# A change to a kernel

A Trainium2 kernel in raw Bass. Each change is traced through the code before it is run; then its result is given, and at the end why.

## The inputs

From the reference program:

~~~python
D_MODEL = 1024
BATCH = 1
SEQ = 512
DEPTH = 2
DEC_BATCH = 8
DEC_SEQ = 4
PAST_LEN = 1024
PAGE_SIZE = 128
M_HEADS = 4
M_HEAD_DIM = D_MODEL // 8
M_WIDTH = M_HEADS * M_HEAD_DIM
CONV_WIDTH = 4
M_CHUNK = 64
A_HEAD_DIM = 64
A_HEADS = (D_MODEL // 2) // A_HEAD_DIM
A_KV_HEADS = A_HEADS // 2
A_GROUP = A_HEADS // A_KV_HEADS
A_WIDTH = A_HEADS * A_HEAD_DIM
A_KV_WIDTH = A_KV_HEADS * A_HEAD_DIM
IDX_HEADS = 8
IDX_DIM = 64
TOPK_MAX = 256
Q_BLOCK = 128
ROPE_THETA = 10000.0
D_FF = ((8 * D_MODEL // 3 + 255) // 256) * 256
NORM_EPS = 1e-6
PROJ_SPLITS = (M_WIDTH, M_WIDTH, M_WIDTH, M_WIDTH, M_HEADS, M_HEADS,
               A_WIDTH, A_KV_WIDTH, A_KV_WIDTH, IDX_HEADS * IDX_DIM, IDX_DIM, IDX_HEADS)
D_IN = sum(PROJ_SPLITS)
MIX_WIDTH = M_WIDTH + A_WIDTH
kernel_name = "hybrid_mlstm_dsa_decoder_step"
_drawn_inputs = setup_inputs
def setup_inputs(seed: int = 0) -> dict:
    key = jax.random.key(seed)
    ks = jax.random.split(key, 24)
    n_pages = PAST_LEN // PAGE_SIZE
    n_used = DEC_BATCH * n_pages
    n_pool = n_used + n_used // 4
    def nrm(k, shape, scale=1.0):
        return scale * jax.random.normal(k, shape, jnp.float32)
    page_table = jax.random.permutation(ks[5], n_pool)[:n_used].reshape(DEC_BATCH, n_pages).astype(jnp.int32)
    b_gate = jnp.concatenate([nrm(ks[13], (DEPTH, M_HEADS), 0.1),
                              3.0 + nrm(ks[14], (DEPTH, M_HEADS), 0.5)], axis=-1)
    return {
        "x_prompt": nrm(ks[0], (BATCH, SEQ, D_MODEL)),
        "x_sample": nrm(ks[1], (DEC_BATCH, DEC_SEQ, D_MODEL)),
        "cache_k": nrm(ks[2], (DEPTH, n_pool, PAGE_SIZE, A_KV_HEADS, A_HEAD_DIM)),
        "cache_v": nrm(ks[3], (DEPTH, n_pool, PAGE_SIZE, A_KV_HEADS, A_HEAD_DIM)),
        "cache_kidx": nrm(ks[4], (DEPTH, n_pool, PAGE_SIZE, IDX_DIM)),
        "page_table": page_table,
        "state_C": nrm(ks[6], (DEPTH, DEC_BATCH, M_HEADS, M_HEAD_DIM, M_HEAD_DIM), 0.1),
        "state_n": nrm(ks[7], (DEPTH, DEC_BATCH, M_HEADS, M_HEAD_DIM), 0.1),
        "state_m": nrm(ks[8], (DEPTH, DEC_BATCH, M_HEADS)),
        "state_conv": nrm(ks[9], (DEPTH, DEC_BATCH, CONV_WIDTH - 1, 2 * M_WIDTH)),
        "g_mix": 1.0 + nrm(ks[10], (DEPTH, D_MODEL), 0.1),
        "w_in": nrm(ks[11], (DEPTH, D_MODEL, D_IN), D_MODEL ** -0.5),
        "conv_w": nrm(ks[12], (DEPTH, CONV_WIDTH, 2 * M_WIDTH), CONV_WIDTH ** -0.5),
        "b_gate": b_gate,
        "g_mout": 1.0 + nrm(ks[15], (DEPTH, M_WIDTH), 0.1),
        "g_q": 1.0 + nrm(ks[16], (DEPTH, A_HEAD_DIM), 0.1),
        "g_k": 1.0 + nrm(ks[17], (DEPTH, A_HEAD_DIM), 0.1),
        "w_out": nrm(ks[18], (DEPTH, MIX_WIDTH, D_MODEL), MIX_WIDTH ** -0.5),
        "g_ffn": 1.0 + nrm(ks[19], (DEPTH, D_MODEL), 0.1),
        "w_gate_up": nrm(ks[20], (DEPTH, D_MODEL, 2 * D_FF), D_MODEL ** -0.5),
        "w_down": nrm(ks[21], (DEPTH, D_FF, D_MODEL), D_FF ** -0.5),
    }
def setup_inputs(seed=0):
    import zlib
    import numpy as np
    out = dict(_drawn_inputs(seed))
    spreads = {}
    factors = {'g_q': 2.869}
    for name, (base, spread) in spreads.items():
        noise = np.random.default_rng([zlib.crc32(name.encode()), seed]).standard_normal(out[name].shape)
        drawn = base * np.exp(spread * noise) if base else spread * noise
        out[name] = __import__('jax').numpy.asarray(drawn.astype(out[name].dtype))
    for name, factor in factors.items():
        out[name] = (out[name] * factor).astype(out[name].dtype)
    return out
~~~

## The kernel

This version passes the check below. Parts that the changes do not touch are left out, as marked.

~~~python
from contextlib import ExitStack
import concourse.bass as bass
from concourse import mybir
F32 = mybir.dt.float32
I32 = mybir.dt.int32
ACT = mybir.ActivationFunctionType
ALU = mybir.AluOpType
AX = mybir.AxisListType
P = 128
D = 1024
KT = D // P
SEQ = 512
DB, DT = 8, 4
NS = DB * DT
T = SEQ + NS
HALF = T // 2
DEPTH = 2
PAGE = 128
PAGES = 8
PAST = PAGE * PAGES
POOL = DB * PAGES * 5 // 4
MH = 4
KVH, QH, IH, HD = 4, 8, 8, 64
# ... lines 24 to 28 left out
KEYS = PAST + NS
# ... lines 30 to 33 left out
SLABS = ([("small", 0, 80)]
# ... lines 35 to 43 left out
def slots_before(i):
    return sum(SLOTS[kind] for kind, _, _ in SLABS[:i])
STORES = 2 + DB + 1 + 2
CONST = [("ident", P), ("ones", P), ("cos", 160), ("sin", 160), ("bcm", NS), ("blk", DB), ("rep", 2 * P),
# ... lines 48 to 53 left out
def build(nc, A, O):
    ctx = ExitStack()
    with ctx:
        def sb(name, cols, rows=P, dt=F32):
            return ctx.enter_context(nc.sbuf_tensor(name, [rows, cols], dt))
        layer_semaphores = []
        def sem(name, layer=True):
            s = ctx.enter_context(nc.semaphore(name))
            if layer:
                layer_semaphores.append(s)
            return s
        s_kpage_in0 = sem("kpage_in0")
        s_kpage_in1 = sem("kpage_in1")
        s_kpage_in2 = sem("kpage_in2")
        s_kpage_in3 = sem("kpage_in3")
        s_vpage_in0 = sem("vpage_in0")
# ... lines 70 to 75 stand in the diff
        s_out_done = sem("out_done")
        s_kipage_in0 = sem("kipage_in0")
        s_kipage_in1 = sem("kipage_in1")
        s_gate_in = sem("gate_in")
        s_g_in = sem("g_in")
# ... lines 81 to 96 left out
        s_kt_turned = sem("kt_turned")
        s_s_pv = sem("s_pv")
# ... lines 99 to 152 left out
        s_s_log = sem("s_log")
        s_kt_copied = sem("kt_copied")
        s_s_neg = sem("s_neg")
        s_s_exp = sem("s_exp")
        s_s_pt = sem("s_pt")
        s_s_ptc = sem("s_ptc")
# ... lines 159 to 189 left out
        s_sample_mask = sem("sample_mask")
        s_s_logits = sem("s_logits")
        s_s_norm = sem("s_norm")
        s_mix_ready = sem("mix_ready")
        s_dve_chain = sem("dve_chain")
# ... lines 195 to 203 left out
        ring = sb("ring", 2 * 4096)
        proj = sb("proj", 13860)
        rawr = sb("rawr", 3 * 571)
        cq = sb("cq", KT * T)
        qk2 = sb("qk2", 4096)
        kiT = sb("kiT", SEQ)
        pen = sb("pen", 3 * SEQ)
        R4 = sb("R4", 4224)
        pen_s = sb("pen_s", KEYS, NS)
# ... lines 213 to 223 left out
        pages = sb("pages", DB * PAGES, 1, I32)
        psum = ctx.enter_context(nc.psum_tensor("psum", [P, 8 * 512], F32))
        def ps(bank, n=1):
            return psum[:, 512 * bank:512 * (bank + n)]
        def const(name, rows=P):
            a, n = CAT[name]
            return con[0:rows, a:a + n]
        ident, ones = const("ident"), const("ones")
        xv = x[:, :].rearrange("p (k t) -> p k t", k=KT)
        xnv = xn[:, :].rearrange("p (k t) -> p k t", k=KT)
        cqv = cq[:, :].rearrange("p (k t) -> p k t", k=KT)
        g80 = proj[:, 0:400].rearrange("p (t c) -> p t c", t=5)
        qi = proj[:, 400:3600].rearrange("p (t h d) -> p t h d", t=5, h=10)
        qk = proj[:, 3600:7440].rearrange("p (t h d) -> p t h d", t=5, h=12)
        va = proj[:, 7440:8720].rearrange("p (t c) -> p t c", t=5)
        mv = proj[:, 8720:11300].rearrange("p (t h c) -> p t h c", t=5, h=MH)
        mo = proj[:, 11300:13860].rearrange("p (t c) -> p t c", t=5)
        hid = proj[:, 0:FT * T].rearrange("p (f t) -> p f t", f=FT)
        htok = proj[:, 400:2960].rearrange("p (t h d) -> p t h d", t=5, h=MH)
        kw = xn[:, 0:2560].rearrange("p (t h d) -> p t h d", t=5, h=MH)
        raw = [rawr[:, 571 * m:571 * m + 571] if m < 3 else R4[:, 1369 + 571 * (m - 3):1369 + 571 * (m - 2)] for m in range(8)]
        qiT = qk2[:, 0:2048].rearrange("p (g t) -> p g t", g=4)
        kiTb = qk2[0:HD, 2048:4096].rearrange("p (s c) -> p s c", s=2)
        c0 = qk2[:, :].rearrange("p (b h d) -> p b h d", b=DB, h=MH)
        qT = qk2[:, 0:2048].rearrange("p (g t) -> p g t", g=4)
        kT2 = qk2[:, 2048:4096].rearrange("p (g t) -> p g t", g=4)
        penv = pen[:, :].rearrange("p (j s) -> p j s", j=3)
        gr = cq[0:MH, 0:7 * T].rearrange("p (r t) -> p r t", r=7)
        rm, ra = pen[0:MH, 0:T], pen[0:MH, T:2 * T]
        relu_p = R4[:, 0:1024].rearrange("p (s c) -> p s c", s=2)
        relu_s = R4[:, 0:2 * KEYS].rearrange("p (g c) -> p g c", g=2)
        ki_pages = R4[:, 2400:3424].rearrange("p (s g d) -> p s g d", s=2, g=PAGES)
        wx = R4[0:NS, 3500:3756]
        sd = R4[:, 0:2048].rearrange("p (s t) -> p s t", s=4)
        dtmp = R4[:, 2048:3072].rearrange("p (s t) -> p s t", s=2)
        ct = R4[:, 3072:4096].rearrange("p (s t) -> p s t", s=2)
        kmask = (R4[0:NS, 2048:3072], R4[0:NS, 1024:2048])
# ... lines 261 to 269 left out
        c_end, n_end = R4[:, 3072:3584], R4[0:1, 3584:4096]
# ... lines 271 to 274 left out
        a_score = proj[:, 400:1936].rearrange("p (s c) -> p s c", s=3)
        a_pt = proj[:, 1936:2960].rearrange("p (s c) -> p s c", s=2)
        atok = proj[:, 2960:3472]
        a_neg = small[:, 328:336]
        a_sum = small[:, 336:352].rearrange("p (s h) -> p s h", s=2)
        s_max = small[:, 352:355]
# ... lines 281 to 289 stand in the diff
        mrow = tiny[0:MH, 46:55]
# ... lines 291 to 305 stand in the diff
            kind, _, n = SLABS[i]
            base = 4096 * (i % 2)
            nk = FT if kind == "down" else KT
            cols = 512 if kind == "ffn" else n
            return ring[:, base:base + nk * cols].rearrange("p (k n) -> p k n", k=nk)
# ... lines 311 to 313 left out
        def sync_layer(block, l):
            @block.sync
            def _(sp):
# ... lines 317 to 322 left out
                sp.dma_start(R4[0:24, 3072:4096], A["state_conv"][lay, :, :, :].rearrange("a b j c -> (a b j) c")).then_inc(s_vec_in, 16)
                def load_slab(i):
                    kind, c, n = SLABS[i]
                    sem = s_slab_in_even if i % 2 == 0 else s_slab_in_odd
                    dst = slab_view(i)
                    if i >= 2:
                        sp.wait_ge(s_out_done, slots_before(i - 1))
                    if kind == "small":
                        for a, b, c in ((0, 8, MI), (8, 80, IK)):
                            sp.dma_start(dst[:, :, a:b], w_in[:, :, c:c + b - a].rearrange("a (k p) n -> p (a k) n", p=P)).then_inc(sem, 16)
                    elif kind == "ffn":
                        for a, c in ((0, c), (256, DFF + c)):
                            sp.dma_start(dst[:, :, a:a + 256], w_gu[:, :, c:c + 256].rearrange("a (k p) n -> p (a k) n", p=P)).then_inc(sem, 16)
                    else:
                        w = {"tok": w_in, "conv": w_in, "out": w_out, "down": w_down}[kind]
                        sp.dma_start(dst, w[:, :, c:c + n].rearrange("a (k p) n -> p (a k) n", p=P)).then_inc(sem, 16)
                def page(i):
                    return bass.ds(l * POOL + sp.value_load(pages[0:1, i:i + 1], min_val=0, max_val=POOL - 1), 1)
                def load_index_keys(b):
                    for g in range(PAGES):
                        src = A["cache_kidx"][page(b * PAGES + g), :, :].rearrange("a p d -> p (a d)")
# ... lines 344 to 371 left out
                sp.dma_start(O["v_p"][lay, 0, :, :, :].rearrange("a (t p) h d -> p (a t) (h d)", p=P), va[:, 0:4, :]).then_inc(s_kv_stored, 16)
                sp.dma_start(O["v_s"][lay, :, :, :, :].rearrange("a b t h d -> (a b t) (h d)"), va[0:NS, 4, :]).then_inc(s_kv_stored, 16)
# ... lines 374 to 378 left out
                sp.dma_start(O["m_s"][lay, :, :].rearrange("a b h -> h (a b)"), mrow[:, 1:9], allow_slow_non_contiguous=True).then_inc(s_kv_stored, 16)
                sp.wait_ge(s_out_done, OUT0)
                sp.dma_start(nrow, A["state_n"][lay, :, :, :].rearrange("a b h d -> (a b) (h d)")).then_inc(s_n0_in, 16)
                def load_pages(b, names):
# ... lines 383 to 389 stand in the diff
                sp.wait_ge(s_tail_copied, 1)
                sp.dma_start(O["conv_p"][lay, 0, :, :].rearrange("a j c -> (a j) c"), tail_rows[0:3, :]).then_inc(s_stored, 16)
                sp.dma_start(O["conv_s"][lay, :, :, :].rearrange("a b j c -> (a b j) c"), tail_rows[3:27, :]).then_inc(s_stored, 16)
                load_both(0)
# ... lines 394 to 403 left out
                sp.wait_ge(s_kv_stored, 16 * 8)
                sp.wait_ge(s_hn_ready, 1)
                load_both(2)
                load_both(3)
# ... lines 408 to 422 stand in the diff
        def pool_layer(block, l):
            @block.gpsimd
            def _(pool):
                pool.memset(mv[:, 0:4, :, P:P + 1], 1.0)
# ... lines 427 to 440 left out
                def mask_keys(h):
                    pool.tensor_tensor(kmask[h % 2].rearrange("p (b d) -> p b d", b=DB), kw[0:NS, 4, h, :].unsqueeze(1).broadcast_to([NS, DB, P]),
                                       const("blk", NS).unsqueeze(2).broadcast_to([NS, DB, P]), ALU.mult).then_inc(s_kmask_ready, 1)
# ... lines 444 to 460 left out
        def act_layer(block, l):
            @block.scalar
            def _(act):
                chain = [0]
                def step(ins):
                    chain[0] += 1
                    ins.then_inc(s_act_chain, 1)
                    act.wait_ge(s_act_chain, chain[0])
                def norm(squares, summed, rstd_ready, out):
# ... lines 470 to 474 left out
                    step(act.activation(out, ps(4, 2).rearrange("p (h t) -> p h t", h=2)[:, :, 0:HALF], ACT.Ln,
                                        bias=eps[:, :], scale=1.0 / D))
                    act.activation(out, out, ACT.Exp, scale=-0.5).then_inc(rstd_ready, 1)
# ... lines 478 to 480 left out
                def token_slab(n, parts):
                    for i in range(3):
                        src = slot(n + i).rearrange("p (t c) -> p t c", t=2)
                        for c, m, dst in parts:
                            if i < 2:
                                ins = act.activation(dst[:, 2 * i:2 * i + 2], like(src[:, :, c:c + m], dst, 1), ACT.Copy)
                            else:
                                ins = act.activation(dst[0:NS, 4], like(src[0:NS, 0, c:c + m], dst, 0), ACT.Copy)
                        ins.then_inc(s_out_free, 1)
                def like(src, dst, free):
                    if len(dst.shape) == 3:
                        return src
                    if free:
                        return src.rearrange("p t (h d) -> p t h d", h=dst.shape[2])
                    return src.rearrange("p (h d) -> p h d", h=dst.shape[2])
                def token_group(n, i, m, dst, func):
                    src = slot(n + i).rearrange("p (t c) -> p t c", t=2)
                    if i < 2:
                        ins = act.activation(dst[:, 2 * i:2 * i + 2], like(src[:, :, 0:m], dst, 1), func)
                    else:
                        ins = act.activation(dst[0:NS, 4], like(src[0:NS, 0, 0:m], dst, 0), func)
# ... lines 502 to 505 left out
                rstd = R4[:, 0:T].rearrange("p (h t) -> p h t", h=2)
                norm(s_sq1, s_sum1, s_rstd1, rstd)
                src = slot(0)[:, 0:400].rearrange("p (t c) -> p t c", t=5)
                act.activation(g80[:, 0:4, :], src[:, 0:4, :], ACT.Copy)
                act.activation(g80[0:NS, 4, :], src[0:NS, 4, :], ACT.Copy).then_inc(s_out_free, 1)
# ... lines 511 to 514 left out
                step(act.activation(gr[:, 2, :], gr[:, 2, :], ACT.Exp, scale=-1.0))
                act.activation(gr[:, 2, :], gr[:, 2, :], ACT.Ln, bias=1.0).then_inc(s_gate_log, 1)
                act.wait_ge(s_gate_rows_ready, 1)
                act.activation(gr[:, 4, :], gr[:, 6, :], ACT.Exp, scale=-1.0)
                act.activation(gr[:, 5, 0:SEQ], gr[:, 0, 0:SEQ], ACT.Exp, bias=negM[:, SEQ - 1:SEQ])
                act.activation(gr[:, 5, SEQ:T], gr[:, 5, SEQ:T], ACT.Exp)
                act.activation(winter, winter, ACT.Exp).then_inc(s_gate_exps, 1)
                for i in range(5):
                    act.wait_ge(s_idx_turned, i + 1)
                    act.activation(qiT[:, i, :] if i < 4 else kiT[:, :], ps(4 + i % 2), ACT.Copy).then_inc(s_idx_copied, 1)
                act.wait_ge(s_idx_turned, 6)
                act.activation(qiTs.rearrange("p b (h t) -> p h b t", h=IH),
                               ps(6)[0:HD, 0:256].rearrange("p (h b t) -> p h b t", h=IH, b=DB), ACT.Copy)
                act.activation(kiTs, ps(6)[0:HD, 256:288], ACT.Copy)
                act.activation(wS, ps(7)[:, 0:64].rearrange("p (g c) -> p g c", g=2), ACT.Copy).then_inc(s_idx_copied, 1)
                token_slab(7, [(0, 256, qk[:, :, 8:12, :]), (256, 256, va)])
                for n in range(3 * IH):
# ... lines 532 to 535 left out
                    act.activation(relu_p[:, n % 2, 0:(j + 1) * P], ps(4 + n % 2)[:, 0:(j + 1) * P], ACT.Relu,
                                   scale=HD ** -0.5).then_inc(s_relu_done, 1)
                for u in range(10):
                    if u < DB:
                        b = u
                        for hf in range(2):
                            act.wait_ge(s_kiturn, 2 * b + hf + 1)
                            if b >= 2:
                                act.wait_ge(s_sdots, 2 * (b - 2) + hf + 1)
                            act.activation(kiTb[:, b % 2, 512 * hf:512 * hf + 512], ps(6 + hf)[0:HD, :], ACT.Copy).then_inc(s_kicopy, 1)
                    if u % 5 in (1, 3, 4):
                        if u < 5:
                            token_group(10, u // 2, 512, mv[:, :, :, 0:P], ACT.Copy)
                        else:
                            token_group(13, (u - 5) // 2, 512, mo, ACT.Sigmoid)
                    if u in (3, 7):
# ... lines 552 to 554 left out
                        act.activation(relu_s[:, u // 4, 0:PAST], ps(4, 2), ACT.Relu, scale=HD ** -0.5).then_inc(s_srelu, 1)
                act.wait_ge(s_snew, 1)
                act.activation(relu_s[:, :, PAST:KEYS], ps(6)[:, 0:64].rearrange("p (g c) -> p g c", g=2), ACT.Relu,
                               scale=HD ** -0.5).then_inc(s_srelu, 1)
                act.wait_ge(s_qk_sums, 1)
                for rows, t in ((P, slice(0, 4)), (NS, slice(4, 5))):
                    step(act.activation(small_ss[0:rows, t, :], small_ss[0:rows, t, :], ACT.Ln, bias=eps[0:rows, :], scale=1.0 / HD))
                    ins = act.activation(small_ss[0:rows, t, :], small_ss[0:rows, t, :], ACT.Exp, scale=-0.5)
                ins.then_inc(s_qk_rstd, 1)
                for m in range(8):
# ... lines 565 to 570 left out
                    act.activation(r_[:, 3:3 + HALF], src[:, 0, 0:HALF], ACT.Copy)
                    act.activation(r_[:, 3 + HALF:3 + SEQ], src[:, 1, 0:SEQ - HALF], ACT.Copy)
                    act.activation(r_[:, 3 + SEQ:571].rearrange("p (b c) -> p b c", b=DB)[:, :, 3:7],
                                   src[:, 1, SEQ - HALF:HALF].rearrange("p (b c) -> p b c", b=DB), ACT.Copy).then_inc(s_out_free, 1)
# ... lines 575 to 579 left out
                act.activation(tail_rows, ps(0, 2)[0:27, :], ACT.Copy).then_inc(s_tail_copied, 1)
                for g in range(8):
# ... lines 582 to 584 left out
                    act.activation(ct[:, g % 2, :], ps(g % 2), ACT.Copy).then_inc(s_c0_copied, 1)
                act.wait_ge(s_s_dt, 1)
                act.activation(sds.rearrange("p h t -> p (h t)"), sds.rearrange("p h t -> p (h t)"), ACT.Exp).then_inc(s_s_de, 1)
                for n in range(4 * MH):
                    act.wait_ge(s_dtmp_ready, n + 1)
                    d = dtmp[:, n % 2, P * (n % 4):SEQ]
                    act.activation(d, d, ACT.Exp).then_inc(s_dexp, 1)
                act.wait_ge(s_c_sum, 1)
                act.activation(c_end, ps(2), ACT.Copy)
                act.activation(n_end, ps(3)[0:1, :], ACT.Copy).then_inc(s_c_copied, 1)
                act.wait_ge(s_hsq, 1)
                for rows, t in ((P, slice(0, 4)), (NS, slice(4, 5))):
                    step(act.activation(hss[0:rows, t, :], hss[0:rows, t, :], ACT.Ln, bias=eps[0:rows, :], scale=1.0 / P))
                    ins = act.activation(hss[0:rows, t, :], hss[0:rows, t, :], ACT.Exp, scale=-0.5)
                ins.then_inc(s_hrstd, 1)
                for h in range(MH):
# ... lines 601 to 604 left out
                    act.activation(mixv[:, h, :], ps(2 * (h % 2), 2)[:, 0:T], ACT.Copy).then_inc(s_mix_copied, 1)
                for g in range(8):
                    act.wait_ge(s_qt_turned, g + 1)
                    act.activation(qT[:, g, :] if g < 4 else kT2[:, g - 4, :], ps(4 + g % 2), ACT.Copy).then_inc(s_qt_copied, 1)
                for n in range(4 * QH + 1):
                    if n < 4 * QH:
                        j, h = n // QH, n % QH
# ... lines 612 to 615 left out
                        act.activation(a_score[:, n % 3, 0:w], a_score[:, n % 3, 0:w], ACT.Exp, bias=a_neg[:, n % 4:n % 4 + 1],
                                       scale=HD ** -0.5, accum_out=a_sum[:, j % 2, h:h + 1]).then_inc(s_a_p, 1)
                    if n >= 1:
                        m = n - 1
                        w = (m // QH + 1) * P
                        act.wait_ge(s_pt_turned, m + 1)
# ... lines 622 to 640 stand in the diff
                    if f == 0:
                        act.wait_ge(s_xn2_ready, KT)
                    if f >= 2:
                        act.wait_ge(s_up_free, f - 1)
                    act.activation(sig(f), ps(0, 2).rearrange("p (h t) -> p h t", h=2)[:, :, 0:HALF], ACT.Silu).then_inc(s_gate_silu, 1)
        def tensor_layer(block, l):
            @block.tensor
            def _(pe):
                def slot(n):
                    if n > FFN0 + 1 and n < DOWN0:
                        pe.wait_ge(s_up_free if n % 2 else s_gate_silu, (n - FFN0) // 2)
                    elif n >= DOWN0:
                        pe.wait_ge(s_out_free, n - 1 - 2 * FT)
                    elif n >= 2:
# ... lines 655 to 670 left out
                def feature_tile(i, n, c, src):
# ... lines 672 to 675 left out
                    for k in range(nk):
                        if n == FFN0:
                            pe.wait_ge(s_xn2_ready, k + 1)
                        for hf in range(2):
                            mm = pe.matmul(out[:, 512 * hf:512 * hf + HALF], w[:, k, c:c + P],
                                           src[:, k, HALF * hf:HALF * hf + HALF], start=(k == 0), stop=(k == nk - 1))
                    mm.then_inc(s_out_done, 1)
                def sum_squares(squares, k):
                    pe.wait_ge(squares, k + 1)
                    for hf in range(2):
                        mm = pe.matmul(ps(4 + hf)[:, 0:HALF], ones, cqv[:, k, HALF * hf:HALF * hf + HALF],
# ... lines 687 to 689 left out
                pe.transpose(ps(6)[:, 0:80], vec[0:80, :], ident[0:80, 0:80])
                for m in range(8):
                    mm = pe.transpose(ps(7)[:, 24 * m:24 * m + 24], R4[0:24, 3072 + P * m:3072 + P * m + P], ident[0:24, 0:24])
# ... lines 693 to 709 left out
                for q in range(2):
                    for c, r, t in [(c, r, t) for t, (c, r) in enumerate(TILES)]:
                        mm = pe.transpose(ps(4 + 2 * q, 2)[0:MH, c:c + r], g80[0:r, t, MH * q:MH * q + MH], ident[0:r, 0:r])
# ... lines 713 to 716 left out
                for g in range(5):
                    if g >= 2:
                        pe.wait_ge(s_idx_copied, g - 1)
                    for t in range(4):
                        mm = pe.transpose(ps(4 + g % 2)[:, P * t:P * t + P], qi[:, t, 2 * g:2 * g + 2, :].rearrange("p h d -> p (h d)"), ident)
                    mm.then_inc(s_idx_turned, 1)
                for h in range(IH + 1):
                    pe.transpose(ps(6)[0:HD, NS * h:NS * h + NS], qi[0:NS, 4, h, :], ident[0:NS, 0:NS])
                pe.wait_ge(s_w_spread, 1)
                for g in range(2):
                    mm = pe.transpose(ps(7)[:, NS * g:NS * g + NS], wx[:, P * g:P * g + P], ident[0:NS, 0:NS])
# ... lines 728 to 731 left out
                for t, (c, r) in enumerate(TILES):
                    for q, row in enumerate((0, 4, 5)):
                        pe.transpose(ps(6)[0:r, 12 * t + MH * q:12 * t + MH * q + MH], gr[:, row, c:c + r], ident[0:MH, 0:MH])
                pe.transpose(ps(6)[0:NS, 60:64], winter, ident[0:MH, 0:MH])
                pe.transpose(ps(6)[0:DB, 64:68], winter.rearrange("p (b t) -> p b t", b=DB)[:, :, 3], ident[0:MH, 0:MH])\
# ... lines 737 to 746 left out
                for u in range(10):
                    b = u
                    if b < DB:
                        pe.wait_ge(s_kipage_in0 if b % 2 == 0 else s_kipage_in1, 16 * PAGES * (b // 2 + 1))
                        for hf in range(2):
                            if b >= 1:
                                pe.wait_ge(s_kicopy, 2 * (b - 1) + hf + 1)
# ... lines 754 to 757 left out
                    if b < DB:
                        r0 = NS * (b % 4)
                        if b == 4:
                            pe.wait_ge(s_srelu, 1)
                        for hf in range(2):
                            pe.wait_ge(s_kicopy, 2 * b + hf + 1)
                            pe.matmul(ps(4 + hf)[r0:r0 + NS, :], qiTs[:, b, :], kiTb[:, b % 2, 512 * hf:512 * hf + 512],
                                      start=True, stop=True).then_inc(s_sdots, 1)
                    if b == DB:
                        for b in range(DB):
                            r0 = NS * (b % 4)
# ... lines 769 to 831 left out
                for h in range(MH):
# ... lines 833 to 835 left out
                    for hf in range(2):
                        mm = pe.matmul(ps(2 * (h % 2) + hf), mv[0:NS, 4, h, 0:P], kmask[h % 2][:, 512 * hf:512 * hf + 512], start=True, stop=True)
                    mm.then_inc(s_u_sum, 1)
                pe.matmul(ps(5)[0:DB, :], const("blk", NS), kw[0:NS, 4, :, :].rearrange("p h d -> p (h d)"), start=True, stop=True)\
# ... lines 840 to 842 left out
                def mem_score(n):
                    h, s = n // 4, n % 4
                    if s == 0:
                        if h >= 2:
                            pe.wait_ge(s_dtmp_ready, 4 * (h - 1))
                        pe.matmul(ps(h % 2), const("sel", MH)[:, P * h:P * h + P], negM[:, 0:SEQ], start=True, stop=True).then_inc(s_negm_bc, 1)
# ... lines 849 to 874 left out
                for h in range(MH):
                    if h >= 2:
                        pe.wait_ge(s_mix_copied, h - 1)
                    for t, (c, r) in enumerate(TILES):
                        mm = pe.transpose(ps(2 * (h % 2), 2)[:, c:c + r], htok[0:r, t, h, :], ident[0:r, 0:r])
                    mm.then_inc(s_mix_turned, 1)
                pe.wait_ge(s_num_read, MH)
                for g in range(8):
# ... lines 883 to 886 left out
                    for t in range(4):
                        src = qk[:, t, 2 * g:2 * g + 2, :] if g < 4 else k_twice[:, t, g - 4, :, :]
                        mm = pe.transpose(ps(4 + g % 2)[:, P * t:P * t + P], src.rearrange("p h d -> p (h d)"), ident)
                    mm.then_inc(s_qt_turned, 1)
                for i in range(4):
                    pe.transpose(ps(6)[:, NS * i:NS * i + NS], qk[0:NS, 4, 2 * i:2 * i + 2, :].rearrange("p h d -> p (h d)"), ident[0:NS, 0:NS])
                for p in range(2):
                    mm = pe.transpose(ps(7)[:, NS * p:NS * p + NS], qk[0:NS, 4, 8 + 2 * p:10 + 2 * p, :].rearrange("p h d -> p (h d)"), ident[0:NS, 0:NS])
# ... lines 895 to 898 left out
                def turn_out(j):
# ... lines 900 to 902 left out
                    for f in range(4):
                        mm = pe.transpose(ps(6)[:, P * f:P * f + P], atok[:, P * f:P * f + P], ident)
                    mm.then_inc(s_a_turned, 1)
                for n in range(4 * QH + 2):
                    if n < 4 * QH:
                        j, h = n // QH, n % QH
# ... lines 909 to 913 left out
                    if 1 <= n <= 4 * QH:
# ... lines 915 to 918 left out
                        for s in range(m // QH + 1):
                            mm = pe.transpose(ps(2 + m % 2)[:, P * s:P * s + P], a_score[:, m % 3, P * s:P * s + P], ident)
                        mm.then_inc(s_pt_turned, 1)
                    if n >= 2:
                        m = n - 2
                        j, h = m // QH, m % QH
# ... lines 925 to 927 left out
                        for s in range(j + 1):
                            mm = pe.matmul(ps(4 + j % 2)[:, HD * h:HD * h + HD], a_pt[:, m % 2, P * s:P * s + P],
                                           va[:, s, HD * (h // 2):HD * (h // 2) + HD], start=(s == 0), stop=(s == j))
                        mm.then_inc(s_pv, 1)
# ... lines 932 to 982 stand in the diff
                    if m >= 2:
                        sum_squares(s_sq2, m - 2)
                sum_squares(s_sq2, KT - 2)
                sum_squares(s_sq2, KT - 1).then_inc(s_sum2, 1)
# ... lines 987 to 992 left out
        def vector_layer(block, l):
            @block.vector
            def _(dve):
                chain = [0]
                def step(ins):
                    chain[0] += 1
                    ins.then_inc(s_dve_chain, 1)
                    dve.wait_ge(s_dve_chain, chain[0])
# ... lines 1001 to 1011 left out
                rstd = R4[:, 0:T]
# ... lines 1013 to 1019 left out
                dve.tensor_tensor(wx.rearrange("p (b h t) -> p b h t", b=DB, h=IH),
                                  const("rep", NS).rearrange("p (b h t) -> p b h t", b=DB, h=IH),
                                  g80[0:NS, 4, 72:80].unsqueeze(1).unsqueeze(3).broadcast_to([NS, DB, IH, DT]),
                                  ALU.mult).then_inc(s_w_spread, 1)
                def rope(buf, h0, nh, tmp):
                    for tiles, r in ((slice(0, 4), P), (slice(4, 5), NS)):
                        nt = 4 if r == P else 1
                        a = buf[0:r, tiles, h0:h0 + nh, 0:32]
                        b = buf[0:r, tiles, h0:h0 + nh, 32:64]
                        cos, sin = (const(n, r).rearrange("p (t d) -> p t d", t=5)[:, tiles, :].unsqueeze(2).broadcast_to([r, nt, nh, 32])
# ... lines 1030 to 1039 left out
                rope(qi, 0, 9, R4)
# ... lines 1041 to 1110 left out
                dve.tensor_copy(pen_s[:, 0:PAST], ps(4, 2)[0:NS, :])
                dve.tensor_tensor(pen_s[:, PAST:KEYS], ps(7)[0:NS, 0:NS], const("newpen", NS), ALU.add).then_inc(s_sscore_copied, 1)
                dve.wait_ge(s_sscore_copied, 1)
                def pick_sample(rounds):
                    for _ in range(rounds):
                        step(dve.max(m8[0:NS, :], pen_s[:, :]))
                        step(dve.match_replace(pen_s[:, :], m8[0:NS, :], pen_s[:, :], GONE))
                for m in range(8):
# ... lines 1119 to 1136 left out
                    if m < 7:
                        pick_sample(1)
                def columns(t, rows, q):
                    return acol[0:rows, t, q, :]
                for t, (_, r) in enumerate(TILES):
# ... lines 1142 to 1155 left out
                dve.tensor_tensor(sds, sds, const("bcm", NS).unsqueeze(1).broadcast_to([NS, MH, NS]), ALU.mult).then_inc(s_s_sd, 1)
                wi = gcols[0:NS, 60:64]
                nqm = R4[0:NS, 0:NS].rearrange("p (h b) -> p h b", h=MH)
                step(dve.tensor_tensor(nqm, ps(7)[0:NS, 0:NS].rearrange("p (h b) -> p h b", h=MH),
                                       const("blk", NS).unsqueeze(1).broadcast_to([NS, MH, DB]), ALU.mult))
                step(dve.tensor_reduce(den[0:NS, 4, :], nqm, AX.X, ALU.add))
# ... lines 1162 to 1196 left out
                for n in range(4 * MH):
                    h, s = n // 4, n % 4
                    if n + 1 < 4 * MH:
                        decays(n + 1)
                    dve.wait_ge(s_dexp, n + 1)
                    dve.wait_ge(s_mem_s, n + 1)
                    if s == 0 and h >= 1:
                        dve.wait_ge(s_num, h)
# ... lines 1205 to 1212 stand in the diff
                step(dve.tensor_scalar(neg, d, -1.0, None, ALU.mult))
                step(dve.tensor_tensor(d, d, neg, ALU.max))
                step(dve.tensor_tensor(d, d, columns(4, NS, 1), ALU.max))
                step(dve.reciprocal(d, d))
                step(dve.tensor_tensor(htok[0:NS, 4, :, :], htok[0:NS, 4, :, :], d.unsqueeze(2).broadcast_to([NS, MH, P]), ALU.mult))
                for t, (_, r) in enumerate(TILES):
                    s = R4[0:r, 0:512].rearrange("p (h d) -> p h d", h=MH)
                    step(dve.tensor_tensor(s, htok[0:r, t, :, :], htok[0:r, t, :, :], ALU.mult))
                    ins = dve.tensor_reduce(hss[0:r, t, :], s, AX.X, ALU.add)
# ... lines 1222 to 1228 left out
                for t, (_, r) in enumerate(TILES):
# ... lines 1230 to 1240 left out
                for h in range(QH):
                    r0, src, p = HD * (h // 2 % 2), HD * (h % 2), h // 4
                    dve.tensor_copy(s_q[r0:r0 + HD, p, :, DT * h:DT * h + DT],
                                    ps(6)[src:src + HD, NS * (h // 2):NS * (h // 2) + NS].rearrange("p (b t) -> p b t", b=DB))
                dve.tensor_copy(kTnew.rearrange("p g s -> p (g s)"), ps(7)[:, 0:2 * NS]).then_inc(s_s_q_ready, 1)
# ... lines 1246 to 1249 left out
                for n in range(4 * QH + 1):
                    if n < 4 * QH:
                        j, h = n // QH, n % QH
                        w = (j + 1) * P
                        dve.wait_ge(s_a_s, n + 1)
                        if n >= 3:
                            dve.wait_ge(s_pt_turned, n - 2)
                        mask = const("pen0") if j == 0 else penv[:, j - 1, 0:w]
                        step(dve.tensor_tensor_reduce(a_score[:, n % 3, 0:w], ps(n % 2)[:, 0:w], mask, 1.0, GONE, ALU.add, ALU.max,
# ... lines 1259 to 1267 stand in the diff
                        dve.wait_ge(s_pv, QH * (j + 1))
                        dve.wait_ge(s_a_p, QH * (j + 1))
                        step(dve.reciprocal(a_sum[:, j % 2, :], a_sum[:, j % 2, :]))
                        if j >= 1:
                            dve.wait_ge(s_a_turned, j)
                        dve.tensor_tensor(atok.rearrange("p (h d) -> p h d", h=QH), ps(4 + j % 2).rearrange("p (h d) -> p h d", h=QH),
                                          a_sum[:, j % 2, :].unsqueeze(2).broadcast_to([P, QH, HD]), ALU.mult).then_inc(s_a_tok, 1)
                        if j >= 1:
                            copy_out(j - 1)
# ... lines 1277 to 1283 stand in the diff
                    dve.tensor_scalar(s_prob, s_prob, s_max[:, 1:2], None, ALU.mult).then_inc(s_s_norm, 1)
                dve.wait_ge(s_s_pv, DB)
                for h in range(QH):
                    p, src, dst = h // 4, HD * (h // 2 % 2), HD * (h % 2)
                    ins = dve.tensor_copy(seqs(mixv[dst:dst + HD, 4 + h // 2, :]),
# ... lines 1289 to 1298 left out
                apply_norm(R4[:, 0:T], 40, s_xn2_ready)
# ... lines 1300 to 1308 left out
        xtok = proj[:, 0:5 * D].rearrange("p (t d) -> p t d", t=5)
        with nc.Block() as block:
            @block.sync
            def _(sp):
# ... lines 1313 to 1317 left out
            def _(pe):
                pe.wait_ge(s_const_in, 16)
                pe.wait_ge(s_x_in, 48)
                for k in range(KT):
                    if k >= 4:
                        pe.wait_ge(s_x_copied, k - 3)
                    for t, (c, r) in enumerate(TILES):
                        mm = pe.transpose(ps(2 * (k % 4), 2)[:, c:c + r], xtok[0:r, t, P * k:P * k + P], ident[0:r, 0:r])
                    mm.then_inc(s_x_turned, 1)
            @block.vector
            def _(dve):
# ... lines 1329 to 1344 left out
        with nc.Block() as block:
            @block.tensor
            def _(pe):
                for t, (c, r) in enumerate(TILES):
                    if t >= 4:
                        pe.wait_ge(s_y_copied, t - 3)
                    for k in range(KT):
                        mm = pe.transpose(ps(2 * (t % 4), 2)[0:r, P * k:P * k + P], xv[:, k, c:c + r], ident)
                    mm.then_inc(s_y_turned, 1)
            @block.vector
            def _(dve):
# ... lines 1356 to 1359 left out
            def _(sp):
                for t, (c, r) in enumerate(TILES):
                    sp.wait_ge(s_y_copied, t + 1)
                    dst = O["y_p"][0, c:c + r, :] if t < 4 else O["y_s"][:, :, :].rearrange("b t d -> (b t) d")
                    sp.dma_start(dst, xtok[0:r, t, :]).then_inc(s_y_stored, 16)
# ... lines 1365 to 1370 left out
_INS = ["x_prompt", "x_sample", "cache_k", "cache_v", "cache_kidx", "page_table", "state_C", "state_n", "state_m", "state_conv",
# ... lines 1372 to 1401 left out
def kernel(**inputs):
# ... lines 1403 to 1415 left out
    for n, shape in _OUTS:
        O[n] = nc.dram_tensor(f"out_{n}_dram", shape, F32, kind="ExternalOutput").ap()
# ... lines 1418 to 1420 left out
~~~

## The check

Each version is built for the chip and then run in the instruction-level simulator with its race detector on. The run must end, and the outputs must be finite and agree with the reference within bounds. A version can fail by a data race, a semaphore race, a deadlock, NaN or inf, wrong values, a read of memory that it has not written, or a refusal by the build. The simulator fills memory that was never written with NaN and refuses most reads of bytes that still belong to an earlier tile. The race detector takes semaphore waits and drains, with what follows from them, as order. Queue order serves between TensorE's matmuls and transposes, except in the row-tile case below; on another engine it does not order a compute instruction's write after an earlier compute instruction's read, whatever the distance. It also counts as data races, when nothing orders them, two engines on one PSUM bank and 32-partition quadrant, reads included; two matmuls from different row tiles of one tiling mode into one bank and quadrant; and two Pool instructions in which different Q7 cores both read or both write the same 16 partitions, the cores being counted from each operand's start partition. A wait on an engine's compute instruction covers its earlier compute instructions. Most reads of SBUF or PSUM bytes last written under another tensor's name are refused, padding included.

## Change 1, to the kernel above

~~~diff
--- before.py
+++ after.py
@@ -70,6 +70,10 @@
         s_vpage_in1 = sem("vpage_in1")
         s_vpage_in2 = sem("vpage_in2")
         s_vpage_in3 = sem("vpage_in3")
+        s_vpage_in4 = sem("vpage_in4")
+        s_vpage_in5 = sem("vpage_in5")
+        s_vpage_in6 = sem("vpage_in6")
+        s_vpage_in7 = sem("vpage_in7")
         s_slab_in_even = sem("slab_in_even")
         s_slab_in_odd = sem("slab_in_odd")
         s_vec_in = sem("vec_in")
@@ -281,9 +285,10 @@
         s_q = kiT[:, :].rearrange("p (g b c) -> p g b c", g=2, b=DB)
         kTnew = small[:, 0:64].rearrange("p (g s) -> p g s", g=2)
         k_twice = proj[:, 11300:13348].rearrange("p (t h i d) -> p t h i d", t=4, h=KVH, i=2)
-        kTb = proj[:, 8720:10768].rearrange("p (g s) -> p g s", g=2)
+        kTb = [proj[:, c:c + 2048].rearrange("p (g s) -> p g s", g=2) for c in (8720, 400)]
         s_prob = proj[:, 10768:11824]
-        s_pt = proj[:, 11824:12976].rearrange("p (g c) -> p g c", g=9)
+        s_pt = [proj[:, c:c + 1152].rearrange("p (g c) -> p g c", g=9) for c in (11824, 2448)]
+        s_logit = (psum[:, 0:KEYS], psum[:, 3 * 512 - NS:3 * 512 - NS + KEYS])
         small_ss = rawr[:, 1024:1084].rearrange("p (t h) -> p t h", t=5)
         m0T = tiny[0:MH, 0:8]
         bgate = tiny[0:MH, 8:10]
@@ -291,15 +296,18 @@
         winter = tiny[0:MH, 10:42]
         decT = tiny[0:8, 42:46]
         acol = gcols[:, 0:60].rearrange("p (t q h) -> p t q h", t=5, q=3)
-        def page_buffer(early, late, b):
-            buf = early if b % 4 < 2 else late
-            return buf[:, 2048 * (b % 2):2048 * (b % 2) + 2048].rearrange("p (g c) -> p g c", g=PAGES)
+        def logit_parts(g, turned):
+            c = NS * g
+            return ((s_logit[g][:, c:c + 512], turned[:, :, 0:512]), (s_logit[g][:, c + 512:c + PAST], turned[:, :, 512:PAST]),
+                    (s_logit[g][:, PAST * (1 - g):PAST * (1 - g) + NS], kTnew))
+        K_PLACE = [b for buf in (ring[:, 0:4096], cq, qk2, ring[:, 0:4096]) for b in (buf, buf)]
+        V_PLACE = [b for buf in (ring[:, 4096:8192], R4, cq, qk2) for b in (buf, buf)]
         def k_pages(b):
-            return page_buffer(ring[:, 0:4096], cq, b)
+            return K_PLACE[b][:, 2048 * (b % 2):2048 * (b % 2) + 2048].rearrange("p (g c) -> p g c", g=PAGES)
         def v_pages(b):
-            return page_buffer(ring[:, 4096:8192], R4, b)
+            return V_PLACE[b][:, 2048 * (b % 2):2048 * (b % 2) + 2048].rearrange("p (g c) -> p g c", g=PAGES)
         k_in = (s_kpage_in0, s_kpage_in1, s_kpage_in2, s_kpage_in3)
-        v_in = (s_vpage_in0, s_vpage_in1, s_vpage_in2, s_vpage_in3)
+        v_in = (s_vpage_in0, s_vpage_in1, s_vpage_in2, s_vpage_in3, s_vpage_in4, s_vpage_in5, s_vpage_in6, s_vpage_in7)
         def sig(f):
             return R4[:, T * (1 + f % 2):T * (1 + f % 2) + T].rearrange("p (h t) -> p h t", h=2)
         def slab_view(i):
@@ -383,7 +391,7 @@
                     for g in range(PAGES):
                         at = page(b * PAGES + g)
                         for name in names:
-                            buf, sem = (k_pages(b), k_in[b % 4]) if name == "cache_k" else (v_pages(b), v_in[b % 4])
+                            buf, sem = (k_pages(b), k_in[b % 4]) if name == "cache_k" else (v_pages(b), v_in[b])
                             sp.dma_start(buf[:, g, :], A[name][at, :, :].rearrange("a p d -> p (a d)")).then_inc(sem, 16)
                 def load_both(b):
                     load_pages(b, ("cache_k", "cache_v"))
@@ -408,15 +416,13 @@
                 for b in range(4, DB):
                     sp.wait_ge(s_kt_turned, 4 * (b - 3))
                     load_pages(b, ("cache_k",))
-                for b in (4, 5):
-                    sp.wait_ge(s_s_pv, b - 3)
+                for b in range(4, DB):
+                    if b == 6:
+                        sp.wait_ge(s_kt_turned, 4 * 6)
                     load_pages(b, ("cache_v",))
-                sp.wait_ge(s_kt_turned, 4 * 6)
+                sp.wait_ge(s_kt_turned, 4 * DB)
                 load_slab(8)
-                for b in (6, 7):
-                    sp.wait_ge(s_s_pv, b - 3)
-                    load_pages(b, ("cache_v",))
-                sp.wait_ge(s_s_pv, 6)
+                sp.wait_ge(s_s_pv, 2)
                 load_slab(9)
                 for i in range(10, len(SLABS)):
                     load_slab(i)
@@ -622,19 +628,25 @@
                         if m >= 2:
                             act.wait_ge(s_pv, m - 1)
                         act.activation(a_pt[:, m % 2, 0:w], ps(2 + m % 2)[:, 0:w], ACT.Copy).then_inc(s_pt_copied, 1)
-                for g in range(2):
-                    for b in range(4 * g, 4 * g + 4):
-                        for i in range(4):
-                            act.wait_ge(s_kt_turned, 4 * b + i + 1)
-                            if b >= 1 and i == 0:
-                                act.wait_ge(s_s_log, b)
-                            act.activation(kTb[:, i // 2, 512 * (i % 2):512 * (i % 2) + 512], ps(3 + i), ACT.Copy).then_inc(s_kt_copied, 1)
+                def copy_keys(b):
+                    for i in range(4):
+                        act.wait_ge(s_kt_turned, 4 * b + i + 1)
+                        if b >= 2 and i == 0:
+                            act.wait_ge(s_s_log, b - 1)
+                        act.activation(kTb[b % 2][:, i // 2, 512 * (i % 2):512 * (i % 2) + 512], ps(5 + i % 2), ACT.Copy).then_inc(s_kt_copied, 1)
+                def sample_probs(g):
                     act.wait_ge(s_s_neg, g + 1)
-                    act.activation(s_prob, ps(0, 3)[:, 0:KEYS], ACT.Exp, bias=s_max[:, 0:1], scale=HD ** -0.5,
+                    act.activation(s_prob, s_logit[g], ACT.Exp, bias=s_max[:, 0:1], scale=HD ** -0.5,
                                    accum_out=s_max[:, 1:2]).then_inc(s_s_exp, 1)
                     act.wait_ge(s_s_pt, g + 1)
-                    act.activation(s_pt[:, 0:8, :].rearrange("p g c -> p (g c)"), ps(3, 2), ACT.Copy)
-                    act.activation(s_pt[0:NS, 8, :], ps(5)[0:NS, 0:P], ACT.Copy).then_inc(s_s_ptc, 1)
+                    act.activation(s_pt[g][:, 0:8, :].rearrange("p g c -> p (g c)"), ps(5, 2), ACT.Copy)
+                    act.activation(s_pt[g][0:NS, 8, :], ps(2)[0:NS, P:2 * P], ACT.Copy).then_inc(s_s_ptc, 1)
+                for b in range(6):
+                    copy_keys(b)
+                sample_probs(0)
+                copy_keys(6)
+                copy_keys(7)
+                sample_probs(1)
                 norm(s_sq2, s_sum2, s_rstd2, rstd)
                 for f in range(FT):
                     act.wait_ge(s_out_done, FFN0 + 2 * f + 1)
@@ -932,51 +944,66 @@
                         if h == 4 and j >= 1:
                             turn_out(j - 1)
                 turn_out(3)
+                def turn_keys(b):
+                    pe.wait_ge(k_in[b % 4], 16 * PAGES * (b // 4 + 1))
+                    if b == 6:
+                        pe.wait_ge(s_s_ptc, 1)
+                    for i in range(4):
+                        if 4 * b + i >= 2:
+                            pe.wait_ge(s_kt_copied, 4 * b + i - 1)
+                        for q in range(4):
+                            pg = 4 * (i % 2) + q
+                            mm = pe.transpose(ps(5 + i % 2)[:, P * q:P * q + P], k_pages(b)[:, pg, P * (i // 2):P * (i // 2) + P], ident)
+                        mm.then_inc(s_kt_turned, 1)
+                def sample_logits(b):
+                    pe.wait_ge(s_kt_copied, 4 * b + 4)
+                    g, r0 = b // 4, NS * (b % 4)
+                    for dst, keys in logit_parts(g, kTb[b % 2]):
+                        for p in range(2):
+                            mm = pe.matmul(dst[r0:r0 + NS, :], s_q[:, p, b, :], keys[:, p, :], start=(p == 0), stop=False,
+                                           skip_group_check=True)
+                    mm.then_inc(s_s_log, 1)
+                def add_mask(g):
+                    pe.wait_ge(s_sample_mask, 1)
+                    for (dst, _), (c, w) in zip(logit_parts(g, kTb[0]), ((0, 512), (512, 512), (PAST, NS))):
+                        mm = pe.matmul(dst, const("rep", NS)[:, P * g:P * g + P], pen_s[:, c:c + w], start=False, stop=True,
+                                       skip_group_check=True)
+                    mm.then_inc(s_s_logits, 1)
+                def turn_probs(g):
+                    pe.wait_ge(s_s_norm, g + 1)
+                    pe.wait_ge(s_kt_copied, 24 if g == 0 else 32)
+                    for i in range(8):
+                        pe.transpose(ps(5, 2)[:, P * i:P * i + P], s_prob[:, NS * g + P * i:NS * g + P * i + P], ident)
+                    new = PAST * (1 - g)
+                    pe.transpose(ps(2)[0:NS, P:2 * P], s_prob[:, new:new + NS], ident).then_inc(s_s_pt, 1)
+                def sample_values(b):
+                    g, r0 = b // 4, NS * (b % 4)
+                    pe.wait_ge(s_s_ptc, g + 1)
+                    pe.wait_ge(v_in[b], 16 * PAGES)
+                    for p in range(2):
+                        out = ps(7)[:, NS * (2 * b + p):NS * (2 * b + p) + NS]
+                        for pg in range(PAGES):
+                            pe.matmul(out, v_pages(b)[:, pg, P * p:P * p + P], s_pt[g][:, pg, r0:r0 + NS], start=(pg == 0), stop=False)
+                        mm = pe.matmul(out, va[0:NS, 4, P * p:P * p + P], s_pt[g][0:NS, 8, r0:r0 + NS], start=False, stop=True)
+                    mm.then_inc(s_s_pv, 1)
                 pe.wait_ge(s_a_copied, 4)
-                for g in range(2):
-                    if g == 1:
-                        pe.wait_ge(s_s_exp, 1)
-                    for b in range(4 * g, 4 * g + 4):
-                        r0 = NS * (b % 4)
-                        pe.wait_ge(k_in[b % 4], 16 * PAGES * (b // 4 + 1))
-                        for i in range(4):
-                            if b >= 1:
-                                pe.wait_ge(s_kt_copied, 4 * (b - 1) + i + 1)
-                            if b == 4 and i == 0:
-                                pe.wait_ge(s_s_ptc, 1)
-                            for q in range(4):
-                                pg = 4 * (i % 2) + q
-                                mm = pe.transpose(ps(3 + i)[:, P * q:P * q + P], k_pages(b)[:, pg, P * (i // 2):P * (i // 2) + P], ident)
-                            mm.then_inc(s_kt_turned, 1)
-                        pe.wait_ge(s_kt_copied, 4 * b + 4)
-                        for hf in range(3):
-                            w = 512 if hf < 2 else NS
-                            for p in range(2):
-                                rhs = kTb[:, p, 512 * hf:512 * hf + 512] if hf < 2 else kTnew[:, p, :]
-                                mm = pe.matmul(ps(hf)[r0:r0 + NS, 0:w], s_q[:, p, b, :], rhs, start=(p == 0), stop=False,
-                                               skip_group_check=True)
-                        mm.then_inc(s_s_log, 1)
-                    pe.wait_ge(s_sample_mask, 1)
-                    for hf in range(3):
-                        w = 512 if hf < 2 else NS
-                        mm = pe.matmul(ps(hf)[:, 0:w], const("rep", NS)[:, P * g:P * g + P], pen_s[:, 512 * hf:512 * hf + w],
-                                       start=False, stop=True, skip_group_check=True)
-                    mm.then_inc(s_s_logits, 1)
-                    pe.wait_ge(s_s_norm, g + 1)
-                    for i in range(9):
-                        w = P if i < 8 else NS
-                        mm = pe.transpose(ps(3, 3)[0:w, P * i:P * i + P], s_prob[:, P * i:P * i + w], ident)
-                    mm.then_inc(s_s_pt, 1)
-                    pe.wait_ge(s_s_ptc, g + 1)
-                    for b in range(4 * g, 4 * g + 4):
-                        r0 = NS * (b % 4)
-                        pe.wait_ge(v_in[b % 4], 16 * PAGES * (b // 4 + 1))
-                        for p in range(2):
-                            out = ps(7)[:, NS * (2 * b + p):NS * (2 * b + p) + NS]
-                            for pg in range(PAGES):
-                                pe.matmul(out, v_pages(b)[:, pg, P * p:P * p + P], s_pt[:, pg, r0:r0 + NS], start=(pg == 0), stop=False)
-                            mm = pe.matmul(out, va[0:NS, 4, P * p:P * p + P], s_pt[0:NS, 8, r0:r0 + NS], start=False, stop=True)
-                        mm.then_inc(s_s_pv, 1)
+                turn_keys(0)
+                for b in range(5):
+                    turn_keys(b + 1)
+                    sample_logits(b)
+                    if b == 3:
+                        add_mask(0)
+                turn_probs(0)
+                sample_logits(5)
+                turn_keys(6)
+                turn_keys(7)
+                sample_logits(6)
+                sample_logits(7)
+                add_mask(1)
+                for b in range(DB):
+                    if b == 4:
+                        turn_probs(1)
+                    sample_values(b)
                 pe.wait_ge(s_mix_ready, 1)
                 for m in range(8):
                     feature_tile(8 + m // 4, OUT0 + m, P * (m % 4), mixv)
@@ -1205,8 +1232,6 @@
                     dve.tensor_tensor(sd[:, s, P * s:SEQ], dtmp[:, n % 2, P * s:SEQ], ps(2 + n % 2)[:, 0:SEQ - P * s], ALU.mult).then_inc(s_sd, 1)
                     if s == 1 and h >= 1:
                         values(h - 1)
-                    else:
-                        pick_sample(1)
                 values(MH - 1)
                 d = den[0:NS, 4, :]
                 neg = small[0:NS, 356:360]
@@ -1259,9 +1284,9 @@
                                                       a_neg[:, 4 + n % 4:5 + n % 4]))
                         dve.tensor_scalar(a_neg[:, n % 4:n % 4 + 1], a_neg[:, 4 + n % 4:5 + n % 4], -HD ** -0.5, None, ALU.mult)\
                            .then_inc(s_a_max, 1)
-                    if n < 12:
+                    if 7 <= n < 4 * QH:
                         pick_sample(1)
-                    elif n == 12:
+                    elif n == 4 * QH:
                         dve.tensor_scalar(pen_s[:, :], pen_s[:, :], GONE / 2, NEG, ALU.is_gt, ALU.mult).then_inc(s_sample_mask, 1)
                     if n >= QH and n % QH == 2 or n == 4 * QH:
                         j = n // QH - 1
@@ -1277,7 +1302,7 @@
                 copy_out(3)
                 for g in range(2):
                     dve.wait_ge(s_s_logits, g + 1)
-                    step(dve.tensor_reduce(s_max[:, 2:3], ps(0, 3)[:, 0:KEYS], AX.X, ALU.max))
+                    step(dve.tensor_reduce(s_max[:, 2:3], s_logit[g], AX.X, ALU.max))
                     dve.tensor_scalar(s_max[:, 0:1], s_max[:, 2:3], -HD ** -0.5, None, ALU.mult).then_inc(s_s_neg, 1)
                     dve.wait_ge(s_s_exp, g + 1)
                     step(dve.reciprocal(s_max[:, 1:2], s_max[:, 1:2]))
~~~

### Trace

1. The hunks, in diff order.
   - Semaphores `s_vpage_in4`–`7` are added.
   - `kTb` and `s_pt` become pairs; new halves are proj 400:2448 and 2448:3600. `s_logit` gives two PSUM ranges.
   - `logit_parts`, `K_PLACE`, `V_PLACE` and an eight-entry `v_in` replace `page_buffer`.
   - The sync loads of V pages and slabs 8 and 9 get new waits.
   - The scalar engine gets `copy_keys` and `sample_probs`.
   - TensorE gets a reordered sample phase.
   - On VectorE, `pick_sample` rounds move and `tensor_reduce` reads `s_logit[g]`.

2. PSUM ranges. KEYS is 1056 and NS is 32. `psum[:, 0:KEYS]` covers banks 0 and 1 and columns 0–31 of bank 2. `psum[:, 3 * 512 - NS:...]` covers 1504–2559, which is columns 480–511 of bank 2, then banks 3 and 4. `logit_parts(1)` has c = 32: the parts are 1536–2047 (bank 3), 2048–2559 (bank 4) and 1504–1535. No matmul crosses a bank. The two groups share bank 2 in disjoint columns.

3. Does key turning deadlock? `turn_keys(b)` waits for `s_kt_copied` at `4 * b + i - 1`, two copies back, which fits banks 5 and 6 alternating. For b=1, i=3 needs 6, so copies 0 and 1 of sequence 1; `copy_keys(1)` waits on no logits. For b=4, i=3 needs 18; `copy_keys(4)` waits for `s_s_log` 3, met by `sample_logits(2)`, issued before `turn_keys(4)`. For b=7, i=3 needs 30; `copy_keys(7)` waits for 6, met by `sample_logits(5)`, issued earlier. `turn_keys(6)` waits for `s_s_ptc` 1, which follows `turn_probs(0)`. No cycle.

4. Is `kTb` overwritten early? `copy_keys(2)` writes half 0 after `s_s_log` 1, the end of `sample_logits(0)`; `copy_keys(7)` writes half 1 after 6, the end of `sample_logits(5)`. Closed. Half 1 covers `a_score`, `a_pt` and part of nothing newer: its first copy follows `s_kt_turned`, after `pe.wait_ge(s_a_copied, 4)` on the same queue, so the prompt's use is over.

5. Pages. K 4 and 5 go to `qk2` after `s_kt_turned` 4 or more; the prompt's score matmuls precede those transposes on TensorE. V 4 and 5 go to `cq` after the K loop's wait for 16, when K 2 and 3 have been read. V 6 and 7 go to `qk2` after 24, when K 4 and 5 have been read. `load_slab(8)` waits for 32, freeing K 6 and 7 in the low ring half; `load_slab(9)` waits for `s_s_pv` 2, freeing V 0 and 1. Each `v_in[b]` receives 8 increments of 16 and is waited on for `16 * PAGES` = 128. Full counts only, as the DMA rule wants.

6. `pick_sample` rounds. Old: 7 in the m loop, 13 in the decay loop (16 less the three with s=1 and h≥1), 12 in attention: 32. New: 7 plus n = 7 to 31, which is 25: 32. The mask comes at n = 32, inside `range(4 * QH + 1)`. Equal.

7. Bank 2 between engines. After `sample_logits(3)`, TensorE runs `add_mask(0)`, whose last matmul raises `s_s_logits` to 1. VectorE then runs `dve.tensor_reduce(s_max[:, 2:3], s_logit[g], AX.X, ALU.max)` with g=0, reading banks 0, 1 and 2 on all 128 partitions. TensorE goes on to b=4: `turn_keys(5)` on banks 5 and 6, then `sample_logits(4)`. That call has g=1, r0=0, and its third part writes bank 2, columns 480–511, partitions 0–31. Is this write ordered after the reduce?

8. Waits on TensorE between `add_mask(0)` and that write: `k_in[1]` at 256, `s_kt_copied` up to 22, and `s_kt_copied` 20. The copies come from the scalar engine, whose stream to that point is `copy_keys(0)` to `copy_keys(5)`, waiting on `s_kt_turned` and `s_s_log` only. The K loads for sequence 5 wait on `s_kt_turned`. None of these waits follows `s_s_neg` or any later VectorE instruction. The first TensorE wait tied to the reduce is `s_s_norm` in `turn_probs(0)`, after `sample_logits(4)`. So the matmul write and the reduce's read share bank 2, quadrant 0, with nothing ordering them.

9. The scalar side has the same gap: `act.activation(s_prob, s_logit[g], ACT.Exp, ...)` for g=0 reads bank 2. It waits for `s_s_neg` 1 and follows `copy_keys(5)`, whose last wait is `s_kt_turned` 24, from `turn_keys(5)`, before `sample_logits(4)`. `sample_logits(4)` waits only for `s_kt_copied` 20. Neither orders the other. The Trainium skill's PSUM page says disjoint columns do not help: two engines on one bank and 32-partition quadrant collide. The stated check counts that as a data race, reads included.

10. The accumulate bits in bank 2. `turn_probs(0)` follows `sample_logits(4)` and transposes into `ps(2)[0:NS, P:2 * P]`, bank 2, quadrant 0. The PSUM page says a first matmul clears the bits of the whole bank on the quadrants written. The kernel's transposes repeatedly replace the same fp32 slices with no start argument, which points to each one starting its own group. Then `add_mask(1)`, with `start=False`, would find columns 480–511 of quadrant 0 cleared and replace sequence 4's new-key logits with the mask alone. That would be finite wrong attention weights for sequence 4, a second fault.

11. Remaining places. `s_prob` for g=1 is rewritten after `s_s_neg` 2, hence after `turn_probs(0)` on TensorE. `s_pt[g]` has separate halves. `turn_probs(1)` uses banks 5 and 6 after `s_kt_copied` 32, and bank 2 after the g=1 normalisation, so after both its readers. These hold.

12. Forecast: the phase order and buffers hold except for bank 2, which both logit groups share. The unordered matmul write of `sample_logits(4)` against VectorE's reduce and the scalar Exp exists on every schedule, since no semaphore path joins them, and is met before the values are compared. The cleared accumulate bits would yield wrong values later. A data race on bank 2 is the likely first failure.

Verdict before the run: it fails with a data race (chance of passing: 4 in 100).

### Result

The version failed with a data race.

~~~text
PsumBankConflict: PSUM bank conflict (core 0): PE WRITE(psum) and the earlier DVE READ(psum) both use PSUM bank 2, partitions 0-31, and nothing orders them: the earlier instruction is DVE instruction #621 and engine PE is only synchronized with DVE instructions through #620.
Prior Instruction I-8196 : DVE TensorReduce wait:S[s_logits]>=1 out=[dt.float32@small_set+354:[[400, 128], [1, 1]]] in=[dt.float32@psum_set:[[4096, 128], [1, 1056]]] op=AluOpType.max axis=AxisListType.X  update:S[dve_chain]++1
Current Instruction I-5438 :  PE Matmult out=[dt.float32@psum_set+1504:[[4096, 32], [1, 32]]] in=[dt.float32@small_set:[[400, 128], [1, 32]], dt.float32@kiT_set+128:[[512, 128], [1, 32]]] start_tensor_calc=True stop_tensor_calc=False tile_size=(128, 32) tile_position=(0, 0) 
  Fi
~~~

## Trying a fix

Steps 7 to 9 found it: Matmult I-5438 is sequence 4's write at +1504, bank 2, and I-8196 is `tensor_reduce`, DVE #621. Step 10's cleared bits count too. Repair: run `sample_logits(4)` after `turn_probs(0)` and `s_s_ptc` 1, past every group 0 reader.

~~~diff
--- before.py
+++ after.py
@@ -989,10 +989,12 @@
                 pe.wait_ge(s_a_copied, 4)
                 turn_keys(0)
-                for b in range(5):
+                for b in range(4):
                     turn_keys(b + 1)
                     sample_logits(b)
-                    if b == 3:
-                        add_mask(0)
+                add_mask(0)
+                turn_keys(5)
                 turn_probs(0)
+                pe.wait_ge(s_s_ptc, 1)
+                sample_logits(4)
                 sample_logits(5)
                 turn_keys(6)
~~~

`s_s_norm` 1 follows the reduce and Exp; `s_s_ptc` 1 follows the copy of the transposed new-key probabilities. Group 1 then starts its own accumulation after that transpose. No cycle appears: `copy_keys(5)` needs `s_s_log` 4, and `copy_keys(6)` needs 5 only after `sample_probs(0)`. `turn_keys(5)` still precedes the softmax wait. The main risk is a fault in the later page loads or in group 1 that the first stop hid. Chance of passing: 88 in 100.

The patched version passed the check.

The pass confirms the new order; it does not test step 10's cleared bits, which the cause counts in, and the patched version was not run on a chip. It cures the fault but orders more than needed: `sample_logits(4)` also holds back its matmuls into banks 3 and 4, and so gives up their overlap with group 0's softmax. The added `s_s_ptc` wait is needed for bank 2, quadrant 0.

## Why change 1 failed

The rule, stated with the check and in the Trainium skill's PSUM page, is that two engines may not use one bank and 32-partition quadrant unordered, even in disjoint columns. The first kernel had `pe.wait_ge(s_s_exp, 1)` before group 1, and both groups' logits then shared banks 0 to 2 safely.

A chip would be harmed where the accesses overlap: the PSUM page measured error 1004 and wrong reads.

The trace in hindsight. The forecast was right. Steps 7 and 8 decided it, naming the exact matmul and reduce.

Step 4 is false where it says half 1 covers "`a_score`, `a_pt`": 400:2448 holds all of `a_score` but only 512 of the 1024 columns of `a_pt` (1936:2960).

The Exp conflict of step 9 was not reported, as the run stopped at the reduce. Step 10's cleared bits were not reached either and rest on a guess that an fp32 transpose clears them. The patched version is clear of that question: its group 1 matmuls into bank 2 follow the transpose of `turn_probs(0)`, and the mask matmul comes before that of `turn_probs(1)`.

To carry over. When a change lets work on two PSUM ranges overlap in time, check each range's edges by bank and 32-partition quadrant. Where two engines share both, find a wait, direct or through other engines, that orders one access after the other, since disjoint columns give no protection.
